# Two-layer hybrid diffusion transformer with MLA, GQA and convolution branches

A Trainium2 kernel in Tile, and a series of changes to it. Each change is traced through the code, then its result is given.

The kernel runs projection stages with `attention` for layers 0 and 1 between them. `attention` walks units of one head and one query chunk: nine steps of two key tiles for a 512-wide chunk, one step for the 256-wide chunk of layer 0. In each step PE writes scores to `p_s`, ACT applies `Exp`, POOL sums the results, and batches of `pv_pair` accumulate in `p_o`, leave through `e1` tiles on ACT and are stored by SP. `max_stream` runs ahead of the steps; its negated row maxima go through DRAM (`z.nm`) into rows 32 and 96 of `q[3]`, where the ones in `zm` or `kS` add them to the scores. Tracked tile dependencies and pool slots order the engines, while the modelled clock `clk` chooses when each stage's `Sched` issues its tasks and which free slots they take.

## The inputs

The reference program's inputs, by name, type and shape:

~~~text
x: float32 [1, 2048, 1024]
c: float32 [1, 1024]
ctx: float32 [1, 256, 1024]
c_ctx: float32 [1024]
norm_w: float32 [2, 1024]
w_mod: float32 [2, 1024, 3072]
b_mod: float32 [2, 3072]
w_in: float32 [2, 1024, 2592]
mla_q_norm: float32 [2, 256]
mla_w_uq: float32 [2, 256, 576]
mla_kv_norm: float32 [2, 128]
mla_w_ukv: float32 [2, 128, 768]
gqa_q_norm: float32 [2, 64]
gqa_k_norm: float32 [2, 64]
conv_dw_w: float32 [2, 31, 256]
conv_dw_b: float32 [2, 256]
conv_ln_w: float32 [2, 256]
conv_ln_b: float32 [2, 256]
conv_pw_w: float32 [2, 256, 256]
conv_pw_b: float32 [2, 256]
w_out: float32 [2, 1024, 1024]
final_norm_w: float32 [1024]
~~~

## The kernel

This version passes the check below. Parts that the changes do not touch are left out, as marked.

~~~python
from collections import defaultdict
from contextlib import ExitStack
from types import SimpleNamespace
import concourse.bass as bass
import concourse.tile as tile
from concourse import mybir
from concourse._compat import with_exitstack
F32 = mybir.dt.float32
F32R = mybir.dt.float32r
AF = mybir.ActivationFunctionType
ALU = mybir.AluOpType
AX = mybir.AxisListType
PSUM = bass.MemoryType.PSUM
DRAM = bass.MemoryType.DRAM
SEQ, NCTX, D, DEPTH = 2048, 256, 1024, 2
NTOK = SEQ + NCTX
NT = NTOK // 128
NK = NTOK // 2
NQ = 5
CH = [(0, 512), (512, 512), (1024, 512), (1536, 512), (2048, 256)]
EPS = 1e-6
KD = D // 128
MH, GH = 6, 6
MQ = 96
KCONV = 31
HALO = KCONV // 2
NPAR = 3 * KD + DEPTH * (24 + KD + 2 + 3 + 2 * KCONV + 8)
NSIDE = 7
NSLOT = 16
NSLOTR = 7
CLIM = 3000
# ... lines 32 to 35 left out
AFTW = True
NMM = 2
LANES, LANES_P = 2, 3
TILES = ["a0", "g0", "a1", "g1", "ckv", "gk", "gv", "gate0", "kr", "ql0", "ql1", "gq0", "gate1", "gate2", "gq1",
         "gate3", "gq2", "gate4", "gate5", "gate6", "gate7"]
CTX_LAST = ("ckv", "kr", "gk", "gv")
FULL = [t for t in TILES if t != "kr"]
HEADS = list(range(MH, MH + GH)) + list(range(MH))
INF = float("inf")
MARGIN = 1000.0
def r32(ap):
    return ap.bitcast(F32R)
def key(ap):
    n = ap.tensor.name
    return (n, ap.offset % 8192 // 512) if n.startswith("big") else n
class Clock:
    COST = {"ACT": (100, 0.832), "DVE": (70, 1.042), "POOL": (150, 2.105)}
    SEM = 250
    LAG = {("ACT", "PE"): 300, ("DVE", "PE"): 280, ("POOL", "PE"): 230, ("PE", "ACT"): 197, ("DVE", "ACT"): 135,
           ("POOL", "ACT"): 100, ("ACT", "ACT"): 148, ("ACT", "DVE"): 150, ("PE", "DVE"): 196, ("DVE", "DVE"): 134,
           ("POOL", "DVE"): 130, ("ACT", "POOL"): 175, ("DVE", "POOL"): 155, ("POOL", "POOL"): 102}
    OWN_TABLE, TABLE_LOAD = (AF.Exp, AF.Silu, AF.Sigmoid, AF.Abs_reciprocal_sqrt), 1300
    def __init__(self):
        self.t = dict.fromkeys(("PE", "ACT", "DVE", "POOL", "SP", "HW", "DMA"), 0.0)
        self.w, self.r, self.by, self.reader = {}, {}, {}, {}
        self.pending = defaultdict(int)
        self.table = None
    @property
    def now(self):
        return self.t["PE"]
    def readable(self, ap):
        n = key(ap)
        return INF if self.pending[n] else self.w.get(n, 0.0) + (self.SEM if n in self.by else 0.0)
    def writable(self, ap):
        n = key(ap)
        return max(self.w.get(n, 0.0), self.r.get(n, 0.0)) + (self.SEM if n in self.by else 0.0)
    def note(self, eng, outs, ins, end):
        for a in outs:
# ... lines 74 to 77 left out
            else:
                self.by.pop(n, None)
        for a in ins:
            n = key(a)
# ... lines 82 to 95 left out
    def issue(self, eng, op, kw):
        outs = [kw["out"]]
        ins = [v for k, v in kw.items() if k != "out" and isinstance(v, bass.AP)]
        assert not any(self.pending[key(a)] for a in ins), "read before its load"
        start = self.start(eng, outs, ins)
        if eng == "PE":
# ... lines 102 to 105 left out
        else:
            fixed, rate = self.COST[eng]
            big = [a for a in ins if a.free_size() > 8]
            if eng == "DVE" and not any(a.space == PSUM for a in big):
                start = max(start, self.t["POOL"])
            if kw.get("func") in self.OWN_TABLE and kw["func"] != self.table:
# ... lines 112 to 114 left out
            if op == "scalar_tensor_tensor":
                end += 50
            if eng == "DVE" and not any(a.space == PSUM for a in big):
                self.t["POOL"] = end
        self.t[eng] = end
        self.note(eng, outs, ins, end)
    def dma(self, out, in_):
        start = max(self.t["SP"], self.readable(in_), self.writable(out))
        self.t["SP"] = start
        self.t["HW"] = max(self.t["HW"], start) + 520
        self.t["DMA"] = max(self.t["DMA"], self.t["HW"]) + max(in_.nbytes(), out.nbytes()) / 360
        self.note(None, [out], [in_], self.t["DMA"] + 1900)
class Engine:
    def __init__(self, clock, name, eng):
        self.clock, self.name, self.eng = clock, name, eng
    def __getattr__(self, op):
        f = getattr(self.eng, op)
        def issue(**kw):
            self.clock.issue(self.name, op, kw)
            return f(**kw)
        return issue
class Slots:
    def __init__(self, clock, tiles):
        self.clock = clock
        self.free = list(tiles)
        self.by_name = {key(t): t for t in tiles}
    def extend(self, tiles):
        self.free += tiles
        self.by_name.update((key(t), t) for t in tiles)
    def when(self, n):
        if len(self.free) < n:
            return INF
        return sorted(self.clock.writable(t) for t in self.free)[n - 1]
    def has(self, n):
        return self.when(n) <= self.clock.now
    def take(self, n=1, leave=0):
        yield lambda: self.when(n + leave)
        self.free.sort(key=self.clock.writable)
        got, self.free = self.free[:n], self.free[n:]
        return got if n > 1 else got[0]
    def give(self, *aps):
        for a in aps:
            t = self.by_name[key(a)]
            assert not any(t is f for f in self.free)
            self.free.append(t)
class Sched:
    def __init__(self, clock, queue):
        self.clock, self.queue = clock, queue
        self.tasks, self.loads, self.stores = [], [], []
        self.slack = 0.0
    def add(self, prio, gen, lim=INF):
        self.tasks.append([prio, gen, None, lim])
        self.tasks.sort(key=lambda t: t[0])
    def load(self, out, in_):
        self.clock.pending[key(out)] += 1
        self.loads.append((out, in_, None))
    def store(self, out, in_, done=None):
        self.clock.pending[key(out)] += 1
        self.stores.append((out, in_, done))
    def when(self, cond):
        if cond is None:
            return 0.0
        if isinstance(cond, (list, tuple)):
            return max((self.when(c) for c in cond), default=0.0)
        if callable(cond):
            return cond()
        return self.clock.readable(cond) + (0.0 if key(cond) in self.clock.by else self.slack)
    def ready(self, task):
        w = self.when(task[2])
        if w == INF or task[3] == INF:
            return w
        return max(w, max(self.clock.t[e] for e in ("ACT", "DVE", "POOL")) - task[3])
    def flush(self):
        c = self.clock
        moved = False
        for q, ahead in ((self.loads, 8000), (self.stores, 4000)):
            i = 0
            while i < len(q):
                if max(c.t["HW"], c.t["DMA"]) > c.now + ahead:
                    break
                out, in_, done = q[i]
                if max(c.readable(in_), c.writable(out) if q is self.loads else 0.0) > c.now:
                    i += 1
                    continue
                q.pop(i)
                self.queue.dma_start(out=out, in_=in_)
                c.dma(out, in_)
                c.pending[key(out)] -= 1
                if done:
                    done()
                moved = True
        return moved
    def poll(self):
        moved = self.flush()
        for task in list(self.tasks):
            while self.ready(task) <= self.clock.now:
                moved = True
                try:
                    task[2] = next(task[1])
                except StopIteration:
                    self.tasks.remove(task)
                    break
                if task[2] is None:
                    break
        return moved
    def run(self, until=None):
        c = self.clock
        while not until() if until else self.tasks or self.loads or self.stores:
            if self.poll():
                continue
            times = [self.ready(t) for t in self.tasks]
            for q, ahead in ((self.loads, 8000), (self.stores, 4000)):
                times += [max(c.readable(i), c.writable(o) if q is self.loads else 0.0,
                              c.t["HW"] - ahead, c.t["DMA"] - ahead) for o, i, _ in q]
            c.t["PE"] = max(c.t["PE"] + 1, min(times))
            assert c.t["PE"] < INF, "stuck"
def runner(q, open_):
    while q or open_[0]:
        yield lambda: 0.0 if q or not open_[0] else INF
        if q:
            yield from q.pop(0)
@with_exitstack
def hybrid_dit(ctx: ExitStack, tc: tile.TileContext, I: dict, out: bass.AP):
    nc = tc.nc
    clk = Clock()
    V, A, G, T = (Engine(clk, n, e) for n, e in
                  (("DVE", nc.vector), ("ACT", nc.scalar), ("POOL", nc.gpsimd), ("PE", nc.tensor)))
    S = nc.sync
    ctx.enter_context(tc.manual_schedule())
    const = ctx.enter_context(tc.tile_pool(name="const", bufs=1))
    dram = ctx.enter_context(tc.tile_pool(name="dram", bufs=1, space=DRAM))
    ident = const.tile([128, 128], F32, name="ident")
    S.dma_start(out=ident, in_=I["ident"])
    ones_f = const.tile([128, 128], F32, name="ones_f")
    nc.vector.memset(ones_f, 1.0)
    ones_r = r32(ones_f)
    blk = const.tile([128, 128], F32, name="blk")
    nc.vector.memset(blk, 0.0)
    nc.vector.memset(blk[0:64, 0:64], 1.0)
    nc.vector.memset(blk[64:128, 64:128], 1.0)
    eps = const.tile([128, 1], F32, name="eps")
    nc.vector.memset(eps, EPS)
    big = [const.tile([128, 2, KD, 512], F32R, name=f"big{i}") for i in range(3)]
    flat = [big[1 + i].rearrange("p a k w -> p (a k w)") for i in range(2)]
    kH = [f[:, 0:NK] for f in flat]
    kL = [f[:, NK:2 * NK] for f in flat]
    vv = [f[:, 2 * NK:3 * NK].bitcast(F32).rearrange("p (j d) -> p j d", d=64) for f in flat]
    kR, kS = (flat[1][:, i * NK:(i + 1) * NK] for i in (3, 4))
    one_row = ones_f[0:1, :].unsqueeze(1).to_broadcast([1, NT // 2, 128])
    zm = const.tile([128, 128], F32, name="zm")
    nc.vector.memset(zm, 0.0)
    nc.vector.memset(zm[32:33, :], 1.0)
    nc.vector.memset(zm[96:97, :], 1.0)
    zm = r32(zm)
    qs = [[const.tile([128, 512], F32R, name=f"q{s}{i}") for s in "hl"] for i in range(NQ)]
    qd0 = const.tile([128, 512], F32R, name="qd0")
# ... lines 271 to 274 left out
    wraw = Slots(clk, [const.tile([128, KD, 128], F32, name=f"wraw{i}") for i in range(2)])
    wset = [[const.tile([128, KD, 128], F32R, name=f"w{s}{i}") for s in "hl"] for i in range(2)]
    def rnd(h, src):
        A.activation(out=h, in_=src, func=AF.Copy)
    def copy(o, src):
        A.activation(out=o, in_=src, func=AF.Copy)
    def rem(eng, lo, src, h):
        eng.tensor_tensor(out=lo, in0=src, in1=h.bitcast(F32), op=ALU.subtract)
    def mul(eng, o, a, b):
        eng.tensor_tensor(out=o, in0=a, in1=b, op=ALU.mult)
    def add(eng, o, a, b):
        eng.tensor_tensor(out=o, in0=a, in1=b, op=ALU.add)
    lent = [const.tile([128, 512], F32, name=f"lent{i}") for i in range(4)]
    tiny = Slots(clk, [const.tile([128, 2, 4], F32, name=f"tiny{i}") for i in range(3)])
    mods = [const.tile([128, 24, 2], F32, name=f"mod{l}") for l in range(DEPTH)]
    ascales = [const.tile([128, KD, 2], F32, name=f"ascale{l}") for l in range(DEPTH)]
    par = const.tile([128, NPAR], F32, name="par")
    S.dma_start(out=par, in_=I["par"])
    col = [0]
    def param(*dims):
        n = 1
        for d in dims:
            n *= d
        t = par[:, col[0]:col[0] + n]
        col[0] += n
        return t.rearrange("p (a b) -> p a b", b=dims[1]) if len(dims) > 1 else t
# ... lines 301 to 304 left out
    sc = const.tile([128, KD, 32], F32, name="sc")
    nc.vector.memset(sc, 0.0)
    nc.scalar.activation(out=sc[:, :, 0:2], in_=cc, func=AF.Silu)
    def chunks_of(l):
        return [0, 1, 2, 3] if l == DEPTH - 1 else [0, 1, 2, 3, 4]
    scratch = []
    for l in range(DEPTH):
        z = SimpleNamespace()
        scratch.append(z)
        def scr(name, shape):
            return dram.tile(shape, F32, name=f"{name}_{l}")
# ... lines 316 to 327 left out
        z.o = {(p, c): scr(f"o{p}_{c}", [2, 128, CH[c][1]]) for p in range(6) for c in cs}
        z.nm = {(h, c): scr(f"nm{h}_{c}", [CH[c][1]]) for h in range(MH + GH) for c in cs}
        z.sm = {c: scr(f"sm{c}", [12, CH[c][1]]) for c in cs}
        z.rc = {c: scr(f"rc{c}", [12, CH[c][1]]) for c in cs}
        z.x = {c: scr(f"x{c}", [KD, 128, CH[c][1]]) for c in cs}
        z.r = {c: scr(f"r{c}", [1, CH[c][1]]) for c in cs}
    def kv_parts(z, kv):
        if kv >= 2:
            h = kv - 2
            r = slice((h % 2) * 64, (h % 2) * 64 + 64)
            hi, lo, src = z.kn[h // 2][0, r, :], z.kn[h // 2][1, r, :], z.vm[:, :, h, :]
        else:
            r = slice(kv * 64, kv * 64 + 64)
            hi, lo, src = z.gk[0, r, :], z.gk[1, r, :], z.vg[:, :, kv, :]
        def tiles(ap):
            return ap.rearrange("p (j q) -> p j q", q=128)
        def of(ap, e):
            return ap.rearrange("p (j e q) -> p e j q", e=2, q=128)[:, e]
        parts = []
        for t, a in ((kH, hi), (kL, lo)):
            for e in range(2):
                parts.append((tiles(t[kv % 2][64 * e:64 * e + 64, :]), of(a, e)))
        if kv == 2:
            for e in range(2):
                for b in range(2):
                    parts.append((tiles(kR[64 * e + 32 * b:64 * e + 32 * b + 32, :]), of(z.kr[0], e)))
                parts.append((tiles(kS[64 * e:64 * e + 32, :]), of(z.kr[1], e)))
                parts.append((tiles(kS[64 * e + 32:64 * e + 33, :]), one_row))
        parts.append((vv[kv % 2], src.rearrange("j p d -> p j d")))
        return [(o.bitcast(F32), i) for o, i in parts]
    def q_parts(z, u, q):
        h, c = u
        W = CH[c][1]
        if h < MH:
            src = z.qm[h, c]
            n = src[:, 0:64, :]
        else:
            src = z.qg[(h - MH) // 2, c]
            n = src[:, (h - MH) % 2 * 64:(h - MH) % 2 * 64 + 64, :]
        parts = []
        for e in (0, 64):
            parts += [(q[i][e:e + 64, 0:W], n[i]) for i in range(2)]
            if h < MH:
                parts += [(q[2][e + 32 * i:e + 32 * i + 32, 0:W], src[i, 64:96, :]) for i in range(2)]
                parts.append((q[3][e:e + 32, 0:W], src[0, 64:96, :]))
        return [(o.bitcast(F32), i) for o, i in parts]
    def m_parts(u, q, row):
        W = CH[u[1]][1]
        return [(q[3][e:e + 1, 0:W].bitcast(F32), row.unsqueeze(0)) for e in (32, 96)]
    def projections(l):
        first, end = l == 0, l == DEPTH
        last = l == DEPTH - 1
        prev = None if first else scratch[l - 1]
        z = None if end else scratch[l]
        sch = Sched(clk, S)
        load, store = sch.load, sch.store
        done = set()
        at_item = [0]
        open_ = [True]
        def after(what):
            return lambda: 0.0 if what in done else INF
        def at(n):
            return lambda: 0.0 if at_item[0] >= n else INF
        def save(dst, src, slot):
            pool = next(p for p in (sb, sr, tiny) if p and key(slot) in p.by_name)
            store(dst, src.bitcast(F32), lambda: pool.give(slot))
        def late(ps, *ins):
            return lambda: max([clk.writable(ps)] + [clk.readable(a) for a in ins]) + MARGIN
        def mm3(ps, ops):
            yield late(ps, *[a for op in ops for a in op])
            n = 3 * len(ops)
            i = 0
            for wh, wl, xh, xl in ops:
                for a, b in ((wh, xh), (wh, xl), (wl, xh)):
                    T.matmul(out=ps, lhsT=a, rhs=b, start=(i == 0), stop=(i == n - 1))
                    i += 1
        def rstd(ps, n, W):
            r0 = (yield from sb.take())[:, 0:W]
            A.activation(out=r0, in_=ps, func=AF.Abs_reciprocal_sqrt, scale=1.0 / n, bias=eps)
            yield r0
            V.scalar_tensor_tensor(out=ps, in0=ps, scalar=EPS * n, in1=r0, op0=ALU.add, op1=ALU.mult)
            V.scalar_tensor_tensor(out=ps, in0=ps, scalar=-0.5 / n, in1=r0, op0=ALU.mult, op1=ALU.mult)
            V.scalar_tensor_tensor(out=ps, in0=ps, scalar=1.5, in1=r0, op0=ALU.add, op1=ALU.mult)
            sb.give(r0)
        def colsum(ps, mat, s):
            yield late(ps, s)
            T.matmul(out=ps, lhsT=mat, rhs=s, start=True, stop=True)
        ochunks = [] if first else chunks_of(l - 1)
        ogroups = [] if first else [[0], [1, 2], ochunks[3:]]
# ... lines 417 to 422 left out
        n_out = len(items)
        if not end:
            for cs in ([0, 1, 4], [2, 3]):
                ids = []
                for nm in TILES:
                    wsrc.append(("i", nm))
                    ids.append(len(wsrc) - 1)
                for q in [ids[0:2]] + [[i] for i in ids[2:-2]] + [ids[-2:]]:
# ... lines 431 to 478 left out
        def operand(who):
            t = big[hold[who]]
            if who[1] == 4:
                t = t[:, 0].rearrange("p (s k) (e w) -> p s (k e) w", s=2, e=2)
            return t[:, 0], t[:, 1]
        def freed(who):
            if before[who] is None:
                return after("S1") if who == ("o", 1) else None
            return after(("item", before[who]))
        def mains():
            for n, (j, c, kind, what) in enumerate(items):
                at_item[0] = n
                W = CH[c][1]
# ... lines 492 to 496 left out
                M = 64 if what == "kr" else 128
# ... lines 498 to 511 left out
            open_[0] = False
        def recip(h, c):
            n = CH[c][1] // 128
            t = (yield from tiny.take())
            load(t[:, 0, 0:n], prev.sm[c][h].rearrange("(p j) -> p j", p=128))
            yield t
            r = t[:, 0, 0:n]
            V.reciprocal(out=r, in_=r)
            yield t
            save(prev.rc[c][h].rearrange("(p j) -> p j", p=128), r, t)
            done.add(("rc", h, c))
        lanes, open_lanes = [], [True]
        def y_k(c, k):
            W = CH[c][1]
# ... lines 526 to 624 left out
        def x_part(c, k):
            t0, W = CH[c]
            if not first:
                return prev.x[c][k]
            return I["x"][k][:, t0:t0 + W] if c < 4 else I["ctx"][k]
# ... lines 630 to 678 left out
            def fetch():
                xk = (yield from sb.take())[:, 0:W]
                load(xk, x_part(c, len(tiles)))
                tiles.append(xk)
# ... lines 683 to 724 left out
            def fetch():
                w = yield from sb.take()
                k, j = todo[len(ws)]
                load(w, I["w_mod"][m, k, :, cols[j]:cols[j] + 512])
                ws.append(w)
                if len(ws) == len(todo):
                    done.add("w_mod")
# ... lines 732 to 803 left out
        def tok(c):
            t0, W = CH[c]
            return slice(t0, t0 + W)
        def post(nm, c, ps):
            if nm == "kr":
                yield from post_kr(c, ps)
# ... lines 810 to 847 left out
        def post_kr(c, ps):
            W = CH[c][1]
# ... lines 850 to 873 left out
        def squared(t, W):
            sq = (yield from sb.take())[:, 0:W]
            A.activation(out=sq, in_=t, func=AF.Square)
            return sq
# ... lines 878 to 926 left out
        def v_out(ps, v, j):
            yield ps
            copy(v[:, 0:384], ps)
            aux.give(ps)
            save(z.vm[j].rearrange("p h d -> p (h d)"), v[:, 0:384], v)
        def split_out(ps, h, lo, P, W, dh, dl):
            yield ps
            rnd(h[0:P, 0:W], ps[0:P, :])
            yield h
            rem(V, lo[0:P, 0:W], ps[0:P, :], h[0:P, 0:W])
            aux.give(ps)
            save(dh, h[0:P, 0:W], h)
            save(dl, lo[0:P, 0:W], lo)
# ... lines 940 to 982 left out
        def q_out(c, ps, h, lo, mt, hd, left):
            W = CH[c][1]
# ... lines 985 to 1029 left out
        def conv_run():
            while conv_left[0]:
                yield lambda: 0.0 if convs or not conv_left[0] else INF
                if convs:
                    conv_left[0] -= 1
                    yield from conv(convs.pop(0))
        def conv(c):
# ... lines 1037 to 1110 left out
            for o in range(2):
                ps = (yield from aux.take())[:, 0:W]
                t = (yield from sb.take())[:, 0:W]
                os_ = slice(o * 128, (o + 1) * 128)
                yield from mm3(ps, [(pw_h[:, i, os_], pw_l[:, i, os_], zs[i][0], zs[i][1]) for i in range(2)])
                yield ps
# ... lines 1117 to 1120 left out
        def first_unit():
            u = HEADS[0], 0
            q4 = [*qs[0], None, qd0]
            a, b = qs[0]
            yield [after(("item", x_last["i", 4]))] + [after(("gk", c)) for c in range(len(CH))]
# ... lines 1126 to 1130 left out
            yield [a, b, kH[0], kL[0]]
            mt, nt = (yield from sb.take()), (yield from sr.take())
            mx, nm = mt[:, 0:24].rearrange("p (q e) -> p q e", e=6), nt[:, 0:4]
            todo = [(n, e, q) for n in range(3) for e in range(2) for q in range(4)]
            left = [len(todo)]
            def lane():
                while todo:
                    n, e, q = todo.pop(0)
                    o, w = n * 512, min(512, NK - n * 512)
                    ps = (yield from aux.take())[:, 0:w]
                    r = slice(64 * e, 64 * e + 64)
                    T.matmul(out=ps, lhsT=a[r, q * 128:q * 128 + 128], rhs=kH[0][r, o:o + w], start=True, stop=True)
                    yield ps
                    V.tensor_reduce(out=mx[:, q, 2 * n + e:2 * n + e + 1], in_=ps, op=ALU.max, axis=AX.X)
                    aux.give(ps)
                    left[0] -= 1
                    yield
            for _ in range(2):
                sch.add(5, lane(), 6000)
            yield lambda: INF if left[0] else 0.0
            V.tensor_reduce(out=nm, in_=mx, op=ALU.max, axis=AX.X, negate=True)
            sb.give(mt)
            row = z.nm[u]
            save(row.rearrange("(j p) -> p j", p=128), nm, nt)
            yield lambda: INF if clk.pending[key(row)] else 0.0
            for o, i in m_parts(u, q4, row):
                load(o, i)
            yield [after(("ql", c)) for c in chunks_of(l)] + [after(("qg", 0, 1))]
            for o, i in q_parts(z, (HEADS[0], 1), [*qs[1], None, None]):
                load(o, i)
        def all_y(todo):
            for c, k in todo:
                yield [after("S0"), lambda: 0.0 if not lanes else INF]
                lanes.append(y_k(c, k))
        def rest_y():
            yield from all_y([(c, k) for c in ochunks[2:] for k in range(KD)])
            open_lanes[0] = False
        sb = aux = mm = sr = wn = None
        if not first:
            sb = Slots(clk, lent)
            sch.add(1, w_loads())
# ... lines 1172 to 1176 left out
            sch.slack = 3000.0
            yield SimpleNamespace(sch=sch, done=done, recip=recip)
            sch.slack = 0.0
        with ExitStack() as es:
            wk = es.enter_context(tc.tile_pool(name=f"wk{l}", bufs=1, reuse_waits="tile"))
            pb = es.enter_context(tc.tile_pool(name=f"pb{l}", bufs=1, space=PSUM, reuse_waits="tile"))
            new = [wk.tile([128, 512], F32, name=f"sb{l}_{i}") for i in range(NSLOT + (10 if end else 0))]
# ... lines 1184 to 1186 left out
            sr = Slots(clk, [] if end else [big[1][:, 1, k, :] for k in range(1, KD)]
                       + [wk.tile([128, 512], F32R, name=f"sr{l}_{i}") for i in range(NSLOTR)])
            wn = Slots(clk, [wk.tile([128, 512 + 2 * HALO], F32, name=f"wn{l}_{i}") for i in range(0 if end else 2)])
            mm = Slots(clk, [pb.tile([128, 512], F32, name=f"mm{l}_{i}") for i in range(3 if end else NMM)])
            aux = Slots(clk, [pb.tile([128, 512], F32, name=f"aux{l}_{i}") for i in range(5 if end else 8 - NMM)])
            if not end:
                sw = es.enter_context(tc.tile_pool(name=f"sw{l}", bufs=1, reuse_waits="tile"))
                p = pars[l]
                qn, kvn, gkn, dww, dwb, lnw, lnb, pwb = p.qn, p.kvn, p.gkn, p.dww, p.dwb, p.lnw, p.lnb, p.pwb
                gqs = p.gqn
                V.tensor_scalar(out=gqs, in0=p.gqn, scalar1=0.125, scalar2=None, op0=ALU.mult)
                uv_h = sw.tile([128, 384], F32R, name=f"uv_h{l}")
                uv_l = sw.tile([128, 384], F32R, name=f"uv_l{l}")
# ... lines 1200 to 1203 left out
            else:
                sch.add(2, rest_y())
                for _ in range(LANES_P):
                    sch.add(2, runner(lanes, open_lanes))
            if not end:
                if first:
                    sch.add(2, stats(0, True, None))
                    sch.add(2, mod_part(0, 0, 0))
                    sch.add(3, stats(1, KEEP1, after(("raw", 1)) if AFTW else after("w_mod")))
# ... lines 1213 to 1227 left out
            sch.run()
    def dma(out, in_):
        S.dma_start(out=out, in_=in_)
        clk.dma(out, in_)
    def attention(l, out_proj):
        z = scratch[l]
        with ExitStack() as ps_:
            pp = ps_.enter_context(tc.tile_pool(name=f"pp{l}", bufs=1, reuse_waits="tile"))
            ac = ps_.enter_context(tc.tile_pool(name=f"ac{l}", bufs=2, reuse_waits="tile"))
            mp = ps_.enter_context(tc.tile_pool(name=f"mp{l}", bufs=3, reuse_waits="tile"))
            op = ps_.enter_context(tc.tile_pool(name=f"op{l}", bufs=2, reuse_waits="tile"))
            fp = ps_.enter_context(tc.tile_pool(name=f"fp{l}", bufs=3, reuse_waits="tile"))
            cd = ps_.enter_context(tc.tile_pool(name=f"cd{l}", bufs=1, reuse_waits="tile"))
            done = out_proj.done
            p_s = ps_.enter_context(tc.tile_pool(name=f"p_s{l}", bufs=2, space=PSUM, reuse_waits="tile"))
            p_o = ps_.enter_context(tc.tile_pool(name=f"p_o{l}", bufs=1, space=PSUM, reuse_waits="tile"))
            p_m = ps_.enter_context(tc.tile_pool(name=f"p_m{l}", bufs=3, space=PSUM, reuse_waits="tile"))
            own = [pp.tile([128, 1024], F32, name=f"p{l}_{i}") for i in range(6)]
            more = [t.rearrange("p k c -> p (k c)") for t in wraw.by_name.values()]
            ring = [*own[0:3], more[0], *own[3:6], more[1]]
            def buffer(u):
                if u[0] == MH - 1 and len(ring) > 6:
                    ring[:] = [t for t in ring if any(t is a for a in own)]
                    done.add("S2")
                ring.append(ring.pop(0))
                return ring[-1]
            f = flat[1][:, 5 * NK:5 * NK + 2048]
            qc = [f[:, 512 * i:512 * i + 512] for i in range(4)] + [cd.tile([128, 512], F32R, name=f"qc{l}")]
            qd = [qd0] + [cd.tile([128, 512], F32R, name=f"qd{l}_{i}") for i in range(1, NQ)]
            for t in qd[1:]:
                nc.gpsimd.memset(t.bitcast(F32), 0.0)
            qall = [[*qs[i], qc[i], qd[i]] for i in range(NQ)]
            def kv_id(h):
                return 2 + h if h < MH else (h - MH) // 3
            def load_kv(kv):
                for o, i in kv_parts(z, kv):
                    dma(out=o, in_=i)
            units = [(h, c) for h in HEADS for c in chunks_of(l)]
            qt = {}
            def load_q(u):
                qt[u] = qall[units.index(u) % NQ]
                assert sum(t is qt[u] for t in qt.values()) == 1
                for o, i in q_parts(z, u, qt[u]):
                    dma(out=o, in_=i)
            rows_due = []
            def rows_step():
                for r in rows_due:
                    r[0] -= 1
                    h, c = u = r[1]
                    row = z.nm[h, c]
                    if r[0] == ROW_IN:
                        dma(row.rearrange("(j p) -> p j", p=128), r[2].bitcast(F32))
                    elif r[0] == 0:
                        for o, i in m_parts(u, qt[u], row):
                            dma(out=o, in_=i)
                while rows_due and rows_due[0][0] <= 0:
                    rows_due.pop(0)
            loaded = [1]
            def max_stream():
                for i, u in enumerate(units[1:], 1):
                    h, c = u
                    n = CH[c][1] // 128
                    ahead = i + 2 if c == 3 else i + 1
                    while loaded[0] < min(ahead, len(units) - 1):
                        loaded[0] += 1
                        load_q(units[loaded[0]])
                    a, _, cr, _ = qt[u]
                    k = kH[kv_id(h) % 2]
                    mx = mp.tile([128, 4, 6], F32, tag="mx", name="mx")
                    nm = mp.tile([128, 4], F32R, tag="nm", name="nm")
                    ops = [(a, k)] + ([(cr, kR)] if h < MH else [])
                    def banks():
                        return [p_m.tile([128, 512], F32, tag="m", name="m") for _ in range(2)]
                    def scores(ps, q, o, w, at=0):
                        for i, (x, y) in enumerate(ops):
                            for e in range(2):
                                r = slice(64 * e, 64 * e + 64)
                                T.matmul(out=ps[e][:, at:at + w], lhsT=x[r, q * 128:q * 128 + 128], rhs=y[r, o:o + w],
                                         start=(i == 0), stop=(i == len(ops) - 1))
                    if c < 4:
                        for q in range(n):
                            for i in range(2):
                                ps = banks()
                                scores(ps, q, i * 512, 512)
                                for e in range(2):
                                    V.tensor_reduce(out=mx[:, q, 2 * i + e:2 * i + e + 1], in_=ps[e], op=ALU.max,
                                                    axis=AX.X)
                                yield
                    ps = banks()
                    for q in range(n):
                        scores(ps, q, NK - 128, 128, q * 128)
                    for e in range(2):
                        V.tensor_reduce(out=mx[:, 0:n, 4 + e], in_=ps[e][:, 0:n * 128].rearrange("p (q k) -> p q k", k=128),
                                        op=ALU.max, axis=AX.X)
                    V.tensor_reduce(out=nm[:, 0:n], in_=mx[:, 0:n, 0 if c < 4 else 4:6], op=ALU.max, axis=AX.X,
                                    negate=True)
                    rows_due.append([ROW_IN + 1, u, nm[:, 0:n]])
                    yield
            st = {}
            def s_pair(u, j, t):
                h, c = u
                W = CH[c][1]
                a, b, cr, d = qt[u]
                hi, lo = kH[kv_id(h) % 2], kL[kv_id(h) % 2]
                ps = p_s.tile([128, 1024], F32, tag="s", name="s")
                ps = ps.rearrange("p (e w) -> p e w", e=2)[:, :, 0:W]
                ks = slice(t // 2 * 128, t // 2 * 128 + 128)
                ops = [(hi[:, ks], a, 64), (hi[:, ks], b, 64), (lo[:, ks], a, 64)]
                if h < MH:
                    ops += [(kR[:, ks], cr, 64), (kS[:, ks], d, 33)]
                else:
                    ops += [(zm, d, 33)]
                for i, (x, y, n) in enumerate(ops):
                    for e in range(2):
                        r = slice(64 * e, 64 * e + n)
                        T.matmul(out=ps[:, e, :], lhsT=x[r, :], rhs=y[r, 0:W], start=(i == 0), stop=(i == len(ops) - 1))
                p = buffer(u)[:, 0:2 * W]
                A.activation(out=p.rearrange("p (e w) -> p e w", e=2), in_=ps, func=AF.Exp)
                return p
            def sums(u, j, p, N):
                s = st.setdefault(u, {})
                side = u[0] >= MH and N > 2
                if j == 0:
                    s["acc"] = p
                elif j == 1:
                    acc = ac.tile([128, 1024], F32, tag="acc", name="acc")
                    add(G, acc, s["acc"], p)
                    s["acc"] = acc
                elif side and j == N - 2:
                    s["p"] = p
                elif side and j == N - 1:
                    s["last"] = s.pop("p"), p, buffer(u)
                else:
                    add(G, s["acc"], s["acc"], p)
            folds = []
            def fold_step():
                while folds:
                    u = folds.pop(0)
                    W = CH[u[1]][1]
                    f = fp.tile([128, 512], F32, tag="f", name="f")[:, 0:W]
                    a = st[u]["acc"]
                    add(V, f, a[:, 0:W], a[:, W:2 * W])
                    st[u]["fold"] = f
            def pv_pair(u, j, t, N, p):
                h, c = u
                W = CH[c][1]
                v = vv[kv_id(h) % 2]
                s = st[u]
                if j == 0:
                    s["o"] = p_o.tile([128, 512], F32, tag="o", name="o")[:, 0:W]
                for e in range(2):
                    T.matmul(out=s["o"][e * 64:e * 64 + 64, :], lhsT=v[:, t + e, :], rhs=p[:, e * W:(e + 1) * W],
                             start=(j == 0), stop=(j == N - 1))
                if j == N - 1:
                    if "last" in s:
                        p0, p1, d = s.pop("last")
                        add(V, d, p0, p1)
                        add(G, s["acc"], s["acc"], d)
                    ended.append(u)
                    e1 = op.tile([128, 512], F32, tag="e1", name="e1")[:, 0:W]
                    A.activation(out=e1, in_=s["o"], func=AF.Copy)
                    r = slice((h % 2) * 64, (h % 2) * 64 + 64)
                    o = z.o[h // 2, c]
                    dma(out=o[0, r, :], in_=e1[0:64, :])
                    dma(out=o[1, r, :], in_=e1[64:128, :])
                    fin.append(u)
            fin, ended = [], []
            def finish(last=False):
                if any(u == (MH - 2, chunks_of(l)[-1]) for u in fin):
                    done.add("S1")
                while fin:
                    W = CH[fin[0][1]][1]
                    us = [u for u in fin if CH[u[1]][1] == W and "fold" in st[u]][0:2 if W == 512 else 1]
                    if not us or (W == 512 and len(us) < 2 and not last):
                        break
                    zs = p_s.tile([128, 1024], F32, tag="s", name="s")[:, 0:W]
                    for e, u in enumerate(us):
                        T.matmul(out=zs[e * 64:e * 64 + 64, :], lhsT=ones_f[:, 0:64], rhs=st[u]["fold"],
                                 start=True, stop=True)
                    P = 64 * len(us)
                    e2 = op.tile([128, 512], F32, tag="e1", name="e2")[:, 0:W]
                    A.activation(out=e2[0:P, :], in_=zs[0:P, :], func=AF.Copy)
                    for e, u in enumerate(us):
                        h, c = u
                        fin.remove(u)
                        st.pop(u)
                        dma(out=z.sm[c][h:h + 1, :], in_=e2[64 * e:64 * e + 1, :])
                        out_proj.sch.add(1, out_proj.recip(h, c))
            LAG = 1
            ROW_IN = 3
            LEAD = 16
            qt[units[0]], qt[units[1]] = qall[0:2]
            o, i = kv_parts(z, 0)[-1]
            dma(out=o, in_=i)
            stream = max_stream()
            behind = LEAD - 9
            steps = []
            for u in units:
                N = 1 if u[1] == 4 else NT // 2
                for j in range(N):
                    steps.append((u, j, (16 if u[1] == 4 else 2 * j), N))
            pend = []
            def batch(pend):
                u, j, _, N, _ = pend[0]
                if N == 1:
                    return 1
                if u[0] == MH - 1:
                    return 3
                return 5 if j == 0 else 4
            for u, j, t, N in steps:
                if u[0] == 0:
                    done.add("S0")
                rows_step()
                p = s_pair(u, j, t)
                if j == N - 1:
                    qt.pop(u)
                if u[0] == MH - 1:
                    out_proj.sch.poll()
                next(stream, None)
                if behind:
                    behind -= 1
                    next(stream)
                sums(u, j, p, N)
                pend.append((u, j, t, N, p))
                if len(pend) >= LAG + batch(pend):
                    finish()
                    if pend[0][3] > 1:
                        folds += ended
                        ended.clear()
                    for x in [pend.pop(0) for _ in range(batch(pend))]:
                        pv_pair(*x)
                    fold_step()
                out_proj.sch.poll()
                h, c = u
                if c == 0 and j == LAG + 1 and (h < MH or (h - MH) % 3 == 0):
                    if kv_id(h) < MH + 1:
                        load_kv(kv_id(h) + 1)
            while pend:
                finish()
                for x in [pend.pop(0) for _ in range(batch(pend))]:
                    pv_pair(*x)
            folds += ended
            fold_step()
            finish(True)
    stage = [projections(l) for l in range(DEPTH + 1)]
    for _ in stage[0]:
        pass
    for l in range(DEPTH):
        attention(l, next(stage[l + 1]))
        for _ in stage[l + 1]:
            pass
_OUT = (1, SEQ, D)
def _rope(n_half, pos):
    import numpy as np
    f = np.float32(10000.0) ** (-np.arange(n_half, dtype=np.float32) / np.float32(n_half))
    ang = pos.astype(np.float32)[None, :] * f.astype(np.float32)[:, None]
    return np.cos(ang).astype(np.float32), np.sin(ang).astype(np.float32)
def _arrays(inputs):
    import numpy as np
    g = {k: np.asarray(v) for k, v in inputs.items()}
    L = DEPTH
    def cols(v):
        return np.ascontiguousarray(v.reshape(L, -1, 128).transpose(0, 2, 1))
# ... lines 1491 to 1495 left out
    def perm(w0):
        return np.concatenate([w0 + h * 64 + ax * 32 + s * 16 + np.arange(16)
                               for h in range(2) for s in range(2) for ax in range(2)])
# ... lines 1499 to 1508 left out
    p2 = perm(0)
    gqn, gkn = (np.concatenate([g[n], g[n]], axis=1)[:, p2][:, :, None] for n in ("gqa_q_norm", "gqa_k_norm"))
    dww = g["conv_dw_w"].reshape(L, KCONV, 2, 128).transpose(0, 3, 2, 1).reshape(L, 128, 2 * KCONV)
    layers = [cols(g["b_mod"]), cols(g["norm_w"]), cols(g["mla_q_norm"]), cols(g["mla_kv_norm"]), gqn, gkn, dww]
# ... lines 1513 to 1520 left out
    a["w_out"] = g["w_out"].reshape(L, KD, 128, KD, 128).transpose(0, 3, 2, 1, 4)
    a["ident"] = np.eye(128, dtype=np.float32)
    row = np.repeat(np.arange(SEQ // 64), 64)
    col = np.tile(np.arange(64), SEQ // 64)
    scale = np.float32(MQ ** -0.5)
    cr, sr = _rope(8, row)
    cc, sc = _rope(8, col)
    c32 = np.concatenate([cr, cr, cc, cc])
    s32 = np.concatenate([-sr, sr, -sc, sc])
    a["ktab"] = np.concatenate([c32, s32])
    a["mtab"] = np.concatenate([np.full((64, SEQ), scale, np.float32), c32 * scale, s32 * scale])
    cr, sr = _rope(16, row)
    cc, sc = _rope(16, col)
    a["gc"] = np.concatenate([cr, cc] * 4)
    a["gs"] = np.concatenate([sr, sc, -sr, -sc] * 2)
    return {k: np.ascontiguousarray(v, dtype=np.float32) for k, v in a.items()}
def kernel(**inputs):
# ... lines 1538 to 1542 left out
    aps = {k: nc.dram_tensor(f"in_{k}", v.shape, F32, kind="ExternalInput").ap() for k, v in arrays.items()}
    o = nc.dram_tensor("out_0", (KD, 128, SEQ), F32, kind="ExternalOutput").ap()
# ... lines 1545 to 1549 left out
~~~

## The check

Each version is built for the chip and then run in the instruction-level simulator with its race detector on. The run must end, and the outputs must be finite and agree with the reference within bounds. A version can fail by a data race (a PSUM bank conflict among them), a semaphore race, a deadlock, NaN or inf, wrong values, a read of memory that it has not written, or a refusal by the build. The simulator fills memory that was never written with NaN and refuses most reads of bytes that still belong to an earlier tile. Tile gives a tile its slot at its first write; tiles of one tag take their slots in the order in which the code first writes them, while other ready work may be reordered; a deadlock over slots is found when the kernel is built.

## Change 1, to the kernel above

~~~diff
--- before.py
+++ after.py
@@ -1321,7 +1321,7 @@
                                         op=ALU.max, axis=AX.X)
                     V.tensor_reduce(out=nm[:, 0:n], in_=mx[:, 0:n, 0 if c < 4 else 4:6], op=ALU.max, axis=AX.X,
                                     negate=True)
-                    rows_due.append([ROW_IN + 1, u, nm[:, 0:n]])
+                    rows_due.append([ROW_IN + 3, u, nm[:, 0:n]])
                     yield
             st = {}
             def s_pair(u, j, t):
~~~

The change raises the count appended to `rows_due` from `ROW_IN + 1` to `ROW_IN + 3`, so each unit's row is stored and read back two steps later. Two things are to be checked: whether `m_parts` fills `q[3]` for every unit, `units[1]` included, before its first `s_pair`, and whether the three `nm` slots of `mp` hold each row until its store.

A 512-wide unit in `max_stream` yields nine times, and its append lies in the ninth `next`. `behind = LEAD - 9` is 7, so steps 0 to 6 call `next` twice, and the ninth call falls in step 4, after that step's `rows_step`. The count starts at 6. Step 7 brings it to 3 and stores the row; steps 8, 9 and 10 bring it to 2, 1 and 0. `m_parts` for `units[1]` is therefore issued in step 10. `units[0]` takes steps 0 to 8, so `s_pair` of `units[1]` with j = 0 runs in step 9.

That `s_pair` multiplies `zm` by 33 rows of `qd[1]`. Rows 32 and 96 still hold the zeros of `nc.gpsimd.memset(t.bitcast(F32), 0.0)`, so no maximum is subtracted. `AF.Exp` receives raw scores from `ps`, and a score above about 88 leaves the fp32 range as inf.

The `nm` slots hold: each store is issued three steps after its reduction, and the third following `nm` is written at least 16 steps after it.

Verdict: it produces NaN or inf.

Result: the version produced NaN or inf.

~~~text
NonfiniteError: dt.float32@s_5942_set:[[1024, 128], [1, 1024]]_acted has 11448 nonfinite elements, 8.734130859375%
~~~

## Change 2, to the kernel above

~~~diff
--- before.py
+++ after.py
@@ -1270,13 +1270,27 @@
                 for o, i in q_parts(z, u, qt[u]):
                     dma(out=o, in_=i)
             rows_due = []
+            turn = mp.tile([128, 64], F32R, name="turn", bufs=1)
+            for e in (0, 64):
+                V.tensor_copy(out=turn[e:e + 64, :], in_=ident[e:e + 64, e:e + 64])
+            def turned(nm):
+                n = nm.shape[1]
+                nt = mp.tile([4, 128], F32R, tag="nt", name="nt", bufs=1)[0:n, :]
+                for e in range(2):
+                    r = slice(64 * e, 64 * e + 64)
+                    ps = p_m.tile([128, 512], F32, tag="m", name="m")[0:n, 0:64]
+                    T.matmul(out=ps, lhsT=nm[r, :], rhs=turn[r, :], start=True, stop=True)
+                    V.tensor_copy(out=nt[:, r], in_=ps)
+                return nt
             def rows_step():
                 for r in rows_due:
                     r[0] -= 1
                     h, c = u = r[1]
                     row = z.nm[h, c]
-                    if r[0] == ROW_IN:
-                        dma(row.rearrange("(j p) -> p j", p=128), r[2].bitcast(F32))
+                    if r[0] == ROW_IN + 1:
+                        r[2] = turned(r[2])
+                    elif r[0] == ROW_IN:
+                        dma(row.rearrange("(j p) -> j p", p=128), r[2].bitcast(F32))
                     elif r[0] == 0:
                         for o, i in m_parts(u, qt[u], row):
                             dma(out=o, in_=i)
@@ -1321,7 +1335,7 @@
                                         op=ALU.max, axis=AX.X)
                     V.tensor_reduce(out=nm[:, 0:n], in_=mx[:, 0:n, 0 if c < 4 else 4:6], op=ALU.max, axis=AX.X,
                                     negate=True)
-                    rows_due.append([ROW_IN + 1, u, nm[:, 0:n]])
+                    rows_due.append([ROW_IN + (3 if i > 1 else 2), u, nm[:, 0:n]])
                     yield
             st = {}
             def s_pair(u, j, t):
@@ -1388,10 +1402,16 @@
                     A.activation(out=e1, in_=s["o"], func=AF.Copy)
                     r = slice((h % 2) * 64, (h % 2) * 64 + 64)
                     o = z.o[h // 2, c]
-                    dma(out=o[0, r, :], in_=e1[0:64, :])
-                    dma(out=o[1, r, :], in_=e1[64:128, :])
+                    later.append((o[0, r, :], e1[0:64, :], None))
+                    later.append((o[1, r, :], e1[64:128, :], None))
                     fin.append(u)
-            fin, ended = [], []
+            fin, ended, later = [], [], []
+            def stores():
+                while later:
+                    o, i, u = later.pop(0)
+                    dma(out=o, in_=i)
+                    if u:
+                        out_proj.sch.add(1, out_proj.recip(*u))
             def finish(last=False):
                 if any(u == (MH - 2, chunks_of(l)[-1]) for u in fin):
                     done.add("S1")
@@ -1411,11 +1431,13 @@
                         h, c = u
                         fin.remove(u)
                         st.pop(u)
-                        dma(out=z.sm[c][h:h + 1, :], in_=e2[64 * e:64 * e + 1, :])
-                        out_proj.sch.add(1, out_proj.recip(h, c))
+                        later.append((z.sm[c][h:h + 1, :], e2[64 * e:64 * e + 1, :], u))
+                    if not last:
+                        break
+                    stores()
             LAG = 1
             ROW_IN = 3
-            LEAD = 16
+            LEAD = 17
             qt[units[0]], qt[units[1]] = qall[0:2]
             o, i = kv_parts(z, 0)[-1]
             dma(out=o, in_=i)
@@ -1450,6 +1472,7 @@
                 sums(u, j, p, N)
                 pend.append((u, j, t, N, p))
                 if len(pend) >= LAG + batch(pend):
+                    stores()
                     finish()
                     if pend[0][3] > 1:
                         folds += ended
@@ -1466,9 +1489,11 @@
                 finish()
                 for x in [pend.pop(0) for _ in range(batch(pend))]:
                     pv_pair(*x)
+                stores()
             folds += ended
             fold_step()
             finish(True)
+            stores()
     stage = [projections(l) for l in range(DEPTH + 1)]
     for _ in stage[0]:
         pass
~~~

The change transposes each row of maxima with `turned` before storing it, raises `LEAD` to 17, and queues output stores in `later` for `stores()` to issue. Two things are to be checked: whether the count chosen by `i > 1` brings each unit's row into `q[3]` before its first `s_pair`, and whether `stores()` drains `later` before a further tile needs the `op` slots of tag `e1`.

`behind` is now 8. The ninth `next` still falls in step 4, where `units[1]` is appended with count 5. Step 5 calls `turned`, step 6 stores, and step 9 reaches 0; there `rows_step` stands before `s_pair`, the unit's first. `units[2]` is appended in step 9, also with count 5, because the inner `for i in range(2)` leaves `i` at 1, and loaded in step 14, before its start at 18. Only 256-wide units skip that loop and get count 6. Later 512-wide units are also appended nine steps before their start, 256-wide ones 17. The closest pair is appended one step apart, chunk 3 with count 5 and then chunk 4 with count 6, so the older entry's `nt` is stored one step before `turned` writes the single slot again.

Tag `e1` has two slots. Each batch begins with `stores()`, which empties `later`. Then `finish` writes at most one `e2`, because of its `break`, and the batch ends at most one unit, since nine steps divide as 5 + 4 or 3 + 3 + 3. That is two tiles per drain.

In layer 0's tail the last batch and the `while pend` loop write one `e1` each before `stores()`, and `finish(True)` drains after every `e2`. Every third tile thus follows issued stores.

Verdict: it passes the check.

Result: the version passed the check.

## Change 3, on top of change 2

~~~diff
--- before.py
+++ after.py
@@ -1335,7 +1335,7 @@
                                         op=ALU.max, axis=AX.X)
                     V.tensor_reduce(out=nm[:, 0:n], in_=mx[:, 0:n, 0 if c < 4 else 4:6], op=ALU.max, axis=AX.X,
                                     negate=True)
-                    rows_due.append([ROW_IN + (3 if i > 1 else 2), u, nm[:, 0:n]])
+                    rows_due.append([ROW_IN + 1, u, nm[:, 0:n]])
                     yield
             st = {}
             def s_pair(u, j, t):
~~~

The change appends every entry to `rows_due` with the count `ROW_IN + 1` in place of `ROW_IN + 2` or `ROW_IN + 3`. Two things are to be checked: whether each entry still meets the `turned` branch of `rows_step` before its store, and whether the source `r[2]` has the shape and element order that `row.rearrange("(j p) -> j p", p=128)` expects.

`rows_step` executes `r[0] -= 1` before it tests the count. An entry appended with `ROW_IN + 1`, which is 4, is first tested at 3. The branch `if r[0] == ROW_IN + 1:` compares with 4, so it never matches, and `turned` is never called. The first test takes the `ROW_IN` branch and stores `r[2]` as appended, which is `nm[:, 0:n]`.

For a 512-wide chunk that source is [128, 4], with `nm[p, q]` belonging to query 128q + p. The destination view is [4, 128], in which position 128j + p belongs to the same query. Both hold 512 elements, but the source is walked partition by partition: position m receives `nm[m // 4, m % 4]`. Position 1 receives the maximum of query 128, and only positions 0 and 511 receive their own.

`m_parts` loads this row in time, before `s_pair`, yet it shifts queries by other queries' maxima. Exponents are no longer bounded near zero. Where a query's own maximum lies some 88 above the borrowed one, `Exp` or the sums that `pv_pair` forms from its values leave the fp32 range.

Verdict: it produces NaN or inf.

Result: the version produced NaN or inf.

~~~text
NonfiniteError: unnamed has 36 nonfinite elements, 0.10986328125%
~~~

## Change 4, on top of change 2

~~~diff
--- before.py
+++ after.py
@@ -245,6 +245,7 @@
     dram = ctx.enter_context(tc.tile_pool(name="dram", bufs=1, space=DRAM))
     ident = const.tile([128, 128], F32, name="ident")
     S.dma_start(out=ident, in_=I["ident"])
+    ident_r = r32(ident)
     ones_f = const.tile([128, 128], F32, name="ones_f")
     nc.vector.memset(ones_f, 1.0)
     ones_r = r32(ones_f)
@@ -1270,16 +1271,13 @@
                 for o, i in q_parts(z, u, qt[u]):
                     dma(out=o, in_=i)
             rows_due = []
-            turn = mp.tile([128, 64], F32R, name="turn", bufs=1)
-            for e in (0, 64):
-                V.tensor_copy(out=turn[e:e + 64, :], in_=ident[e:e + 64, e:e + 64])
             def turned(nm):
                 n = nm.shape[1]
                 nt = mp.tile([4, 128], F32R, tag="nt", name="nt", bufs=1)[0:n, :]
                 for e in range(2):
                     r = slice(64 * e, 64 * e + 64)
                     ps = p_m.tile([128, 512], F32, tag="m", name="m")[0:n, 0:64]
-                    T.matmul(out=ps, lhsT=nm[r, :], rhs=turn[r, :], start=True, stop=True)
+                    T.matmul(out=ps, lhsT=nm[r, :], rhs=ident_r[r, r], start=True, stop=True)
                     V.tensor_copy(out=nt[:, r], in_=ps)
                 return nt
             def rows_step():
@@ -1287,10 +1285,8 @@
                     r[0] -= 1
                     h, c = u = r[1]
                     row = z.nm[h, c]
-                    if r[0] == ROW_IN + 1:
-                        r[2] = turned(r[2])
-                    elif r[0] == ROW_IN:
-                        dma(row.rearrange("(j p) -> j p", p=128), r[2].bitcast(F32))
+                    if r[0] == ROW_IN:
+                        dma(row.rearrange("(j p) -> p j", p=128), r[2].bitcast(F32))
                     elif r[0] == 0:
                         for o, i in m_parts(u, qt[u], row):
                             dma(out=o, in_=i)
@@ -1335,7 +1331,7 @@
                                         op=ALU.max, axis=AX.X)
                     V.tensor_reduce(out=nm[:, 0:n], in_=mx[:, 0:n, 0 if c < 4 else 4:6], op=ALU.max, axis=AX.X,
                                     negate=True)
-                    rows_due.append([ROW_IN + (3 if i > 1 else 2), u, nm[:, 0:n]])
+                    rows_due.append([ROW_IN + 3, u, nm[:, 0:n]])
                     yield
             st = {}
             def s_pair(u, j, t):
@@ -1432,9 +1428,6 @@
                         fin.remove(u)
                         st.pop(u)
                         later.append((z.sm[c][h:h + 1, :], e2[64 * e:64 * e + 1, :], u))
-                    if not last:
-                        break
-                    stores()
             LAG = 1
             ROW_IN = 3
             LEAD = 17
~~~

The change stores `nm` untransposed, leaving `turned` uncalled, appends every row with `ROW_IN + 3`, and drops the `break` and `stores()` from the loop in `finish`. Two things are to be checked: whether the two `op` slots of tag `e1` suffice for tiles whose stores wait in `later`, and whether `m_parts` loads the row of `units[1]` before that unit's first `s_pair`.

In layer 0, chunks 2, 3 and 4 of a head are folded when the second batch of the next head's chunk 0 begins. After `stores()`, `finish` writes two `e2` tiles there and, for every next head but 5, `pv_pair` one `e1`: three tiles on two slots. The third `Copy` waits on ACT for the first `e2`'s stores, five steps on in the code. Ahead of them on SP, `load_q` refills buffers already read and `rows_step` stores an `nm` reduced before the wait. Neither needs that `Copy`, so these transfers close no circle.

`behind` is 8, and the ninth `next`, in step 4, appends `units[1]` with count 6. Step 7 reaches 3 and stores `nm`; step 10 reaches 0 and issues `m_parts`. `units[0]` ends with step 8, so `s_pair` of `units[1]` runs first in step 9.

There rows 32 and 96 of `qd[1]` still hold the memset zeros. Through `zm` they subtract nothing, `AF.Exp` gets raw scores from `ps`, and those above about 88 become inf.

Verdict: it produces NaN or inf.

Result: the version produced NaN or inf.

~~~text
NonfiniteError: dt.float32@s_5948_set:[[1024, 128], [1, 1024]]_acted has 11448 nonfinite elements, 8.734130859375%
~~~

## Change 5, to the kernel above

~~~diff
--- before.py
+++ after.py
@@ -1388,10 +1388,16 @@
                     A.activation(out=e1, in_=s["o"], func=AF.Copy)
                     r = slice((h % 2) * 64, (h % 2) * 64 + 64)
                     o = z.o[h // 2, c]
-                    dma(out=o[0, r, :], in_=e1[0:64, :])
-                    dma(out=o[1, r, :], in_=e1[64:128, :])
+                    later.append((o[0, r, :], e1[0:64, :], None))
+                    later.append((o[1, r, :], e1[64:128, :], None))
                     fin.append(u)
-            fin, ended = [], []
+            fin, ended, later = [], [], []
+            def stores():
+                while later:
+                    o, i, u = later.pop(0)
+                    dma(out=o, in_=i)
+                    if u:
+                        out_proj.sch.add(1, out_proj.recip(*u))
             def finish(last=False):
                 if any(u == (MH - 2, chunks_of(l)[-1]) for u in fin):
                     done.add("S1")
~~~

The change makes `pv_pair` append the two stores of `e1` to a new list `later` and defines `stores()` to issue them. Two things are to be checked: whether every entry of `later` reaches a `dma` so that `z.o` is written before the next projection loads it, and whether each `e1` tile keeps its `op` slot until its last reader.

Each unit's last `pv_pair` used to issue two `dma` calls, one for each 64-partition half of `e1`, and these were how `attention` wrote `z.o`. Now both become entries of `later`. Only `stores()` pops that list, and it is local to `attention`, whose batch block, `while pend` loop and tail never call it. For layer 0 that leaves 2 entries for each of 60 units, all unissued.

`z.o` is made by `scr` as DRAM tiles, such as [2, 128, 512] for pair 3 and chunk 0, which heads 6 and 7 should fill. Nothing holds the next stage back: `fin.append(u)` remains, so `finish` still stores the sums to `z.sm` and adds `recip`. The layer 1 projection therefore loads `z.o` with no byte of it written, and finds NaN throughout.

The `e1` slots are no obstacle. With the transfers gone, the `Copy` is the tile's only accessor, so its slot is free after it. The `e2` tiles are still stored directly, and the build meets no circle.

Verdict: it produces NaN or inf.

Result: the version produced NaN or inf.

~~~text
NonfiniteError: o3_0_0_194 has 65536 nan elements, 100%
~~~

## Change 6, on top of change 2

~~~diff
--- before.py
+++ after.py
@@ -1287,10 +1287,8 @@
                     r[0] -= 1
                     h, c = u = r[1]
                     row = z.nm[h, c]
-                    if r[0] == ROW_IN + 1:
-                        r[2] = turned(r[2])
-                    elif r[0] == ROW_IN:
-                        dma(row.rearrange("(j p) -> j p", p=128), r[2].bitcast(F32))
+                    if r[0] == ROW_IN:
+                        dma(row.rearrange("(j p) -> p j", p=128), r[2].bitcast(F32))
                     elif r[0] == 0:
                         for o, i in m_parts(u, qt[u], row):
                             dma(out=o, in_=i)
~~~

The change removes the call of `turned` from `rows_step` and stores `nm` through the `"(j p) -> p j"` view, keeping the counts appended to `rows_due`. Two things are to be checked: whether the stored element order matches the row that `m_parts` reads back, and whether each `nm` tile keeps its `mp` slot until its store at `ROW_IN`.

In `scores` the slice `q * 128:q * 128 + 128` is the stationary operand, so partition p of that bank holds query 128q + p, and `nm[p, q]` is its negated maximum. The view `"(j p) -> p j"` puts `nm[p, j]` at position 128j + p of the row. `m_parts` reads the row contiguously into one partition, so column m of `q[3]` belongs to query m. For the 256-wide chunk n is 2, and the same mapping fills 256 positions. The order matches.

With `behind` at 8, `units[1]` is appended in step 4 with count 5: it is stored in step 6 and loaded in step 9, where `rows_step` precedes the unit's first `s_pair`. `units[2]` is appended in step 9, also with count 5, because the inner `for i in range(2)` leaves `i` at 1, stored in step 11 and loaded in step 14, before its start at 18. Later units are appended at least nine steps before their start, with count 5 or, for 256-wide ones, 6.

Tag `nm` has three slots, so the third following tile reuses one. The tightest case is `units[1]` to `units[4]` in layer 0, written in steps 4 and 19, and every store is issued two or three steps after its reduction. `turn` keeps two writes and no reader, which its release permits.

Verdict: it passes the check.

Result: the version passed the check.

## Change 7, on top of change 2

~~~diff
--- before.py
+++ after.py
@@ -1335,7 +1335,7 @@
                                         op=ALU.max, axis=AX.X)
                     V.tensor_reduce(out=nm[:, 0:n], in_=mx[:, 0:n, 0 if c < 4 else 4:6], op=ALU.max, axis=AX.X,
                                     negate=True)
-                    rows_due.append([ROW_IN + (3 if i > 1 else 2), u, nm[:, 0:n]])
+                    rows_due.append([ROW_IN + 3, u, nm[:, 0:n]])
                     yield
             st = {}
             def s_pair(u, j, t):
~~~

The change appends every entry to `rows_due` with `ROW_IN + 3`, dropping the `ROW_IN + 2` case. Two things are to be checked: whether the single `nt` slot is stored before the next call of `turned` writes it, and whether `m_parts` loads the row of `units[1]` into `q[3]` before that unit's first `s_pair`.

An entry with count 6 meets `turned` two steps after its append and its store three steps after. The closest appends are those of chunks 3 and 4 in layer 0, one step apart: `units[3]` in step 18 and `units[4]` in step 19. In step 21 `rows_step` visits the older entry first and issues its store, and only then calls `turned` for the newer one. The single `nt` slot is always stored before its next write.

`units[1]` has less room. With `behind` at 8, steps 0 to 7 call `next` twice, and the ninth call, which appends this unit, falls in step 4. Step 6 turns the row, step 7 stores it, steps 8 and 9 leave the count at 2 and 1, and step 10 issues `m_parts`. `units[0]` occupies steps 0 to 8, so the first `s_pair` of `units[1]` is in step 9.

That `s_pair` reads rows 32 and 96 of `qd[1]` through `zm` while they still hold the memset zeros. The scores in `ps` reach `AF.Exp` unshifted, and any above about 88 gives inf.

Verdict: it produces NaN or inf.

Result: the version produced NaN or inf.

~~~text
NonfiniteError: dt.float32@s_5958_set:[[1024, 128], [1, 1024]]_acted has 11448 nonfinite elements, 8.734130859375%
~~~
